# A change to a kernel

A Trainium2 kernel in raw Bass. Each change is traced through the code before it is run; then its result is given, and at the end why.

## The inputs

From the reference program:

~~~python
D_MODEL = 2048
BATCH = 1
SEQ = 256
DEPTH = 1
CHUNK = 64
MIX_WIDTH = D_MODEL
GLA_HEADS = 4
GLA_DV = MIX_WIDTH // 2 // GLA_HEADS
GLA_DK = GLA_DV // 2
GLA_GATE_RANK = 16
GLA_TAU = 16.0
RET_HEADS = 4
RET_DV = MIX_WIDTH // 2 // RET_HEADS
RET_DK = RET_DV
ROPE_BASE = 10000.0
PEER_HEADS = 8
PEER_NKEYS = 128
PEER_N = PEER_NKEYS * PEER_NKEYS
PEER_QDIM = 256
PEER_TOPK = 16
PEER_TOKEN_BLOCK = 128
LN_EPS = 1e-5
DEEPNORM_ALPHA = (2 * DEPTH) ** 0.25
DEEPNORM_BETA = (8 * DEPTH) ** -0.25
PROJ_SIZES = (GLA_HEADS * GLA_DK, GLA_HEADS * GLA_DK, GLA_HEADS * GLA_DV, GLA_HEADS * GLA_DV, GLA_GATE_RANK,
              RET_HEADS * RET_DK, RET_HEADS * RET_DK, RET_HEADS * RET_DV, RET_HEADS * RET_DV)
PROJ_COLS = sum(PROJ_SIZES)
VALUE_SLOTS = (2, 7)
kernel_name = "hybrid_gla_retention_peer_block"
_drawn_inputs = setup_inputs
def setup_inputs(seed: int = 0) -> dict:
    key = jax.random.key(seed)
    ks = jax.random.split(key, 16)
    f32 = jnp.float32
    def nrm(k, shape, scale):
        return jax.random.normal(k, shape, f32) * scale
    col_scale = jnp.concatenate([jnp.full((n,), DEEPNORM_BETA if i in VALUE_SLOTS else 1.0, f32)
                                 for i, n in enumerate(PROJ_SIZES)])
    return {
        "x": nrm(ks[0], (BATCH, SEQ, D_MODEL), 1.0),
        "w_in": nrm(ks[1], (DEPTH, D_MODEL, PROJ_COLS), D_MODEL ** -0.5) * col_scale,
        "w_gla_gate_up": nrm(ks[2], (DEPTH, GLA_GATE_RANK, GLA_HEADS * GLA_DK), GLA_GATE_RANK ** -0.5),
        "b_gla_gate": nrm(ks[3], (DEPTH, GLA_HEADS * GLA_DK), 0.1),
        "gla_norm_g": 1.0 + nrm(ks[4], (DEPTH, GLA_HEADS * GLA_DV), 0.02),
        "ret_norm_g": 1.0 + nrm(ks[5], (DEPTH, RET_HEADS * RET_DV), 0.02),
        "w_out": nrm(ks[6], (DEPTH, MIX_WIDTH, D_MODEL), MIX_WIDTH ** -0.5 * DEEPNORM_BETA),
        "ln1_g": 1.0 + nrm(ks[7], (DEPTH, D_MODEL), 0.02),
        "ln1_b": nrm(ks[8], (DEPTH, D_MODEL), 0.02),
        "w_peer_q": nrm(ks[9], (DEPTH, D_MODEL, PEER_HEADS * PEER_QDIM), D_MODEL ** -0.5),
        "peer_subkeys": nrm(ks[10], (DEPTH, PEER_HEADS, 2, PEER_NKEYS, PEER_QDIM // 2), (PEER_QDIM // 2) ** -0.5),
        "peer_u": nrm(ks[11], (DEPTH, PEER_N, D_MODEL), D_MODEL ** -0.5),
        "peer_v": nrm(ks[12], (DEPTH, PEER_N, D_MODEL), DEEPNORM_BETA),
        "ln2_g": 1.0 + nrm(ks[13], (DEPTH, D_MODEL), 0.02),
        "ln2_b": nrm(ks[14], (DEPTH, D_MODEL), 0.02),
    }
def setup_inputs(seed=0):
    import zlib
    import numpy as np
    out = dict(_drawn_inputs(seed))
    spreads = {}
    factors = {'gla_norm_g': 3.24, 'ret_norm_g': 3.302, 'ln2_g': 2.781, 'ln2_b': 2.788}
    for name, (base, spread) in spreads.items():
        noise = np.random.default_rng([zlib.crc32(name.encode()), seed]).standard_normal(out[name].shape)
        drawn = base * np.exp(spread * noise) if base else spread * noise
        out[name] = jnp.asarray(drawn.astype(out[name].dtype))
    for name, factor in factors.items():
        out[name] = (out[name] * factor).astype(out[name].dtype)
    return out
~~~

## The kernel

This version passes the check below. Parts that the changes do not touch are left out, as marked.

~~~python
import numpy as np
from contextlib import ExitStack
import concourse.bass as bass
from concourse import mybir
F32 = mybir.dt.float32
F32R = mybir.dt.float32r
U32 = mybir.dt.uint32
ALU = mybir.AluOpType
ACT = mybir.ActivationFunctionType
AX = mybir.AxisListType
P = 128
T, D = 256, 2048
TT, KT = T // P, D // P
# ... lines 14 to 16 left out
RH, RDK, RDV = 4, 256, 256
RANK = 16
PH, NK, TOPK = 8, 128, 16
COL = 512
EPS = 1e-5
ALPHA = 2 ** 0.25
LOW = -3.0e38
GQ, GV, GLR = 0, 1024, 3072
RQ, RV = GLR + RANK, GLR + RANK + 2048
U_PICK, U_TURN, U_SPREAD = 25, 51, 64
# ... lines 27 to 32 stand in the diff
A_END, V_END, B_END, O_END, Q_END = 6, 10, 14, 18, 22
STEPS = 8
VRING = 8
LEAD = 3
RING, HI_RING = 8, 4
# ... lines 38 to 41 left out
def constants():
# ... lines 43 to 45 left out
    half = RDK // 2
    inv = np.float32(10000.0) ** (-np.arange(half, dtype=np.float32) / np.float32(half))
# ... lines 48 to 62 left out
def build(nc, x, w_in, w_up, b_gate, gla_g, ret_g, w_out, ln1_g, ln1_b, w_q, subkeys, peer_u, peer_v,
          ln2_g, ln2_b, keep_c, mix_c, out):
    ctx = ExitStack()
    with ctx:
        sem = lambda name: ctx.enter_context(nc.semaphore(name))
        base = -(-nc.sbuf_base // 64) * 64
        K = 1024
        def at(name, off, shape, dt=F32):
            return nc.alloc_sbuf_tensor_at(name, shape, dt, offset=base + off)
        BIG, HT, WRK, CST = 0, 128 * K, 160 * K, 200 * K
# ... lines 73 to 100 left out
        ln1g_sb, ln1b_sb = at("ln1g_sb", BIG + 48 * K, [P, D]), at("ln1b_sb", BIG + 56 * K, [P, D])
# ... lines 102 to 114 left out
        sel_ab = at("sel_ab", BIG + 120 * K, [P, 2, TT * PH, TOPK], U32)
        sel_f = at("sel_f", BIG + 122 * K, [P, 2, TT * PH, TOPK])
        ijg = at("ijg", BIG + 124 * K, [P, 3, TT, P])
        u_raw = [at(f"u_raw{s}", off, [P, 4 * COL]) for s, off in enumerate((WRK, WRK + 8 * K, BIG + 64 * K))]
        u_t = at("u_t", WRK + 16 * K, [P, UR, 4 * P])
        u_lo = at("u_lo", WRK + 16 * K, [P, UR, 4 * P], F32R)
        u_hi = at("u_hi", WRK + 28 * K, [P, UR, 4 * P], F32R)
# ... lines 122 to 126 left out
        pick_tmp = at("pick_tmp", BIG + 112 * K, [P, 4, P])
        pick_at = at("pick_at", BIG + 114 * K, [P, 2, P], U32)
        cross_sb = [at("cross_early", CST + 2560, [P, T]), at("cross_late", CST + 6656, [P, T])]
        HALF = D // 2
        v_raw = at("v_raw", WRK, [P, VRING, HALF])
        v_lo = at("v_lo", WRK, [P, VRING, HALF], F32R)
# ... lines 133 to 142 stand in the diff
        sp_w = at("sp_w", CST + 6144, [P, P])
        sp_rows = at("sp_rows", HT + 16 * K, [P, S_CHUNK, FAR])
        far_sum = at("far_sum", WRK + 32 * K, [P, FAR])
        ln2g_sb = at("ln2g_sb", WRK + 32 * K, [P, D])
        ln2b_sb = at("ln2b_sb", BIG, [P, D])
        h1_dram = nc.dram_tensor("h1_dram", [T, D], F32, kind="Internal").ap()
        NEAR = P * (P // 2) * P
        act_dram = nc.dram_tensor("act_dram", [2 * NEAR, 1], F32, kind="Internal").ap()
        act_near = act_dram[0:NEAR].rearrange("(j n) o -> j (n o)", j=P)
        act_far = act_dram[NEAR:2 * NEAR].rearrange("(i j t) o -> i j (t o)", j=P, t=P)
        at_dram = nc.dram_tensor("at_dram", [P, 2 * P], U32, kind="Internal").ap()
        gate_dram = nc.dram_tensor("gate_dram", [P, P], F32, kind="Internal").ap()
# ... lines 155 to 182 left out
        def tile_w(half, il):
            return act_w[:, half, :, bass.ds(il, 1), :].rearrange("p q o t -> p q (o t)")
        def by_four(row):
            return row.rearrange("p (q t) -> p q t", t=4)
# ... lines 187 to 190 left out
        keep_in, mix_in, glrw_in, wup_in = sem("keep_in"), sem("mix_in"), sem("glrw_in"), sem("wup_in")
        wup_zero, glr_half = sem("wup_zero"), sem("glr_half")
        x_in = [sem(f"x_in{i}") for i in range(4)]
        x_half, raw_half, hi_half, lo_half = sem("x_half"), sem("raw_half"), sem("hi_half"), sem("lo_half")
        raw_in = [sem(f"raw_in{i}") for i in range(RING)]
        step_free, hi_done, lo_done, acc_free = sem("step_free"), sem("hi_done"), sem("lo_done"), sem("acc_free")
        tr_done, tr_hi, tr_lo = sem("tr_done"), sem("tr_hi"), sem("tr_lo")
        glrw_hi, glrw_lo, glr_done, glrT_done, logit_done = (sem(n) for n in ("glrw_hi", "glrw_lo", "glr_done", "glrT_done", "logit_done"))
        logsig_act, b_done, decay_act, decay_d, decay_done = (sem(n) for n in ("logsig_act", "b_done", "decay_act", "decay_d", "decay_done"))
        lvl_diff, lvl_exp, lvl_ready, lvl_mm, lvl_acc = (sem(n) for n in ("lvl_diff", "lvl_exp", "lvl_ready", "lvl_mm", "lvl_acc"))
        far_sb, lvl_free, o_mm, o_norm = sem("far_sb"), sem("lvl_free"), sem("o_mm"), sem("o_norm")
        rot_done, rs_mm, ra_done, ro_mm, ro_norm = (sem(n) for n in ("rot_done", "rs_mm", "ra_done", "ro_mm", "ro_norm"))
        sig_done, stat_done, rstd_done, gains_in = (sem(n) for n in ("sig_done", "stat_done", "rstd_done", "gains_in"))
        x2_in, ln1_in, y_half, h1_out, h1_in, h1_made = (sem(n) for n in ("x2_in", "ln1_in", "y_half", "h1_out", "h1_in", "h1_made"))
        ln1_rows_in = sem("ln1_rows_in")
        n_block = sem("n_block")
        busy_rows = sem("busy_rows")
        sk_in, sk_mm, sk_sb, score_mm, score_sb = (sem(n) for n in ("sk_in", "sk_mm", "sk_sb", "score_mm", "score_sb"))
        soft_d, soft_e, ijg_done, ijg_mm, ijg_sb = (sem(n) for n in ("soft_d", "soft_e", "ijg_done", "ijg_mm", "ijg_sb"))
        u_in = [sem(f"u_in{s}") for s in range(3)]
        ut_done, uhi_done, ulo_done, uparts_free, gelu_done, gelu_free = (
            sem(n) for n in ("ut_done", "uhi_done", "ulo_done", "uparts_free", "gelu_done", "gelu_free"))
        cross_done, u_sum = sem("cross_done"), sem("u_sum")
        iota_done, ones_done, hot_done, spread_mm, spread_free = sem("iota_done"), sem("ones_done"), sem("hot_done"), sem("spread_mm"), sem("spread_free")
        v_in = [sem(f"v_in{i}") for i in range(4)]
        v_hi_done, m_hi_done, v_lo_done, v_free, sum_done = sem("v_hi_done"), sem("m_hi_done"), sem("v_lo_done"), sem("v_free"), sem("sum_done")
        tok_in, picks_done, picks_out, picks_in = sem("tok_in"), sem("picks_done"), sem("picks_out"), sem("picks_in")
        near_out, far_done = sem("near_out"), sem("far_done")
        far_out = [sem(f"far_out{s}") for s in range(2)]
        act_in = [sem(f"act_in{s}") for s in range(2)]
# ... lines 221 to 227 stand in the diff
        wq_rows = w_q[0].rearrange("(q f l) n -> q l f n", q=4, f=KT)
        u_rows = peer_u[0].rearrange("(i b l) (q d) -> i q l b d", b=4, l=32, q=4)
        v_rows = peer_v[0].rearrange("(i j) d -> i j d", j=P)
        def raw_count(g):
            return 16 * (g + 1) if not isinstance(g, int) or g < O_END else 16 * O_END + 64 * (g + 1 - O_END)
        def used(g, k=STEPS - 1):
            return RING + STEPS * g + k + 1
# ... lines 235 to 238 left out
        def _(sp):
            def load_step(g, k, w, col):
                sp.wait_ge(step_free, STEPS * g + k + 1)
                sp.dma_start(raw[:, k, :].rearrange("p (k n) -> p k n", k=2), w_rows(w, k)[:, :, bass.ds(col, COL)]).then_inc(raw_in[k], 16)
            def load(g, w, col):
                for k in range(STEPS):
# ... lines 245 to 262 left out
            with nc.allow_non_contiguous_dma(reason="two constants a token"):
                sp.dma_start(tok[:], keep_c[:, 2 * P:2 * P + 2]).then_inc(tok_in, 16)
            load(1, win, GQ + COL)
            sp.dma_start(mixc[:], mix_c).then_inc(mix_in, 16)
            with sp.Fori(2, A_END) as g:
                load(g, win, RQ + (g - 2) * COL)
            for g in range(A_END, B_END):
                half, first = divmod(g - A_END, 4)
                load(g, win, (GV if first < 2 else RV) + 2 * COL * half + COL * (first % 2))
                if g == V_END + 1:
                    sp.wait_ge(ro_mm, RH)
                    sp.dma_start(x_again[:], x[0].rearrange("(a p) d -> p a d", p=P)).then_inc(x2_in, 16)
                    with nc.allow_non_contiguous_dma(reason="2 x 2048 values, one channel a partition"):
                        for n, w in enumerate((ln1_g, ln1_b)):
                            for q in range(4):
                                sp.dma_start(ln_rows[32 * q:32 * q + 32, n, :], w[0].rearrange("(q f l) -> q l f", q=4, f=KT)[q]).then_inc(ln1_in, 16)
                if g == A_END + 2:
# ... lines 280 to 291 stand in the diff
                    sp.wait_ge(step_free, STEPS * g + k + 1)
                    for q in range(4):
                        sp.dma_start(raw[32 * q:32 * q + 32, k, :].rearrange("p (k n) -> p k n", k=2),
                                     wq_rows[q][:, 2 * k:2 * k + 2, col:col + COL]).then_inc(raw_in[k], 16)
                if g == O_END + 1:
# ... lines 297 to 300 left out
            def load_u(i, s):
                for q in range(4):
                    sp.dma_start(u_raw[s][32 * q:32 * q + 32, :].rearrange("p (b d) -> p b d", b=4),
                                 u_rows[bass.ds(i, 1), q].rearrange("i l b d -> l (i b) d")).then_inc(u_in[s], 16)
# ... lines 305 to 316 left out
            def far_store(n, s):
                sp.wait_ge(far_done, n + 1)
                sp.dma_start(act_far[bass.ds(n, 1)].rearrange("i j t -> (i j) t"), far_act[:, s, :]).then_inc(far_out[s], 16)
# ... lines 320 to 328 left out
            sp.sem_inc(v_free, VRING)
            def load_v(i, s):
                sp.dma_start(v_raw[:, 2 * s:2 * s + 2, :].rearrange("p a b -> p (a b)"), v_rows[bass.ds(i, 1)].rearrange("i j d -> j (i d)")).then_inc(v_in[s], 16)
            for s in range(2):
                sp.wait_ge(ut_done, 4 * (P - 1) + 4 * s)
                load_v(s, s)
                far_store(P // 2 - 4 + s, s)
            sp.wait_ge(uparts_free, UR + 4 * P)
            for s in range(2, 4):
                load_v(s, s)
            for s in range(2):
                far_store(P // 2 - 2 + s, s)
            with sp.Fori(1, P // 8 + 1) as ii:
# ... lines 342 to 374 stand in the diff
                sp.dma_start(out[0, a * P:(a + 1) * P, c], h1_again[:, a, c]).then_inc(out_done, 16)
            for b in range(2):
                store(0, b, y_done, b + 1)
            for b in range(2):
                store(0, 2 + b, y_pool, b + 1)
# ... lines 380 to 383 left out
        def act_turn(act, use, c):
            act.wait_ge(tr_done, use * 8 + c + 1)
            act.activation(xT_hi[:, 2 * c:2 * c + 2, :].rearrange("p a b -> p (a b)"), bank(4 + c % 4), ACT.Copy).then_inc(tr_hi, 1)
        def act_scaled_turn(act, c):
# ... lines 388 to 392 left out
            act.activation(xT_hi[:, 2 * c:2 * c + 2, :].rearrange("p a b -> p (a b)"), bank(4 + c % 4), ACT.Copy).then_inc(tr_hi, 1)
        @block.scalar
        def _(act):
            def hi_steps(g, ks):
                for k in ks:
                    act.wait_ge(raw_in[k], raw_count(g))
                    act.wait_ge(step_free, used(g, k - HI_RING))
                    act.activation(w_hi[:, k % HI_RING, :], raw[:, k, :], ACT.Copy).then_inc(hi_done, 1)
            def evac_n(g, dst, tile):
                act.wait_ge(step_free, used(g))
                act.activation(dst[:, tile:tile + 4, :], bank(2 * (g % 2), 2).rearrange("p (a b) -> p a b", a=4), ACT.Copy).then_inc(acc_free, 1)
            def evac_t(g):
                act.wait_ge(step_free, used(g))
                act.activation(proj_v[:, :, (g - A_END) * COL:(g - A_END + 1) * COL], ps[:, 2 * (g % 2):2 * (g % 2) + 2, :], ACT.Copy).then_inc(acc_free, 1)
# ... lines 407 to 426 left out
            act.activation(w_hi[:, 0, 0:COL], raw[:, 0, 0:COL], ACT.Copy).then_inc(hi_half, 1)
            act_turn(act, 0, 0)
            act.wait_ge(raw_in[0], 16)
            act.activation(w_hi[:, 0, COL:2 * COL], raw[:, 0, COL:2 * COL], ACT.Copy).then_inc(hi_done, 1)
# ... lines 431 to 437 left out
            act.activation(glr_both[:], glr_raw[:], ACT.Copy).then_inc(glrw_hi, 1)
# ... lines 439 to 442 left out
            act.activation(glr_x[0:STACK, :], bank(4)[0:STACK, T:2 * T], ACT.Copy).then_inc(glr_half, 1)
# ... lines 444 to 506 left out
            def u_high(ii, j, fs):
                for f in fs:
                    act.wait_ge(ut_done, ii * 24 + 4 * j + f + 1)
                    act.activation(u_hi[:, slot(j, f), :], u_t[:, slot(j, f), :], ACT.Copy).then_inc(uhi_done, 1)
            def cross(ii, j, late):
                act.wait_ge(uparts_free, ii * 24 + 4 * j + UR + 4)
                act.activation(cross_sb[late][:], u_bank(j)[:, T:2 * T], ACT.Copy).then_inc(cross_done, 1)
            def gelu(ii, j, far):
                act.wait_ge(u_sum, ii * 6 + j + 1)
                z = u_bank(j)[:, 0:T]
                if far:
                    if not isinstance(ii, int) or ii * 6 + j >= P // 2 + 2:
                        act.wait_ge(far_out[j % 2], 16 * (ii * 3 + j // 2 - P // 4))
                    act.activation(far_act[:, j % 2, :], z[:, P:T], ACT.Gelu).then_inc(far_done, 1)
                act.activation(u_bank(j)[:, T:2 * T] if far else tile_w(0, ii * 6 + j), z if far else by_four(z), ACT.Gelu).then_inc(gelu_done, 1)
# ... lines 522 to 526 left out
            def ones(n):
                act.activation(act_w[:, 1, 4 * n:4 * n + 4].rearrange("p q (a i) t -> p (q a) (i t)", i=P // 4), iota.unsqueeze(1).to_broadcast([P, 8, P]),
                               ACT.Copy, bias=1.0, scale=0.0).then_inc(ones_done, 1)
# ... lines 530 to 537 left out
            act.activation(iota_ps, iota, ACT.Copy).then_inc(iota_done, 1)
# ... lines 539 to 546 left out
            for i in range(U_TURN // 6 * 6, U_SPREAD + 2):
                u_tile(i // 6, i % 6, 1)
                if i == U_TURN + 1:
                    act.wait_ge(ijg_mm, 1)
                    act.activation(pick_i[:], bank(4)[:, 0:T], ACT.Copy).then_inc(ijg_sb, 1)
                    act.wait_ge(picks_done, 1)
                    act.dma_start(at_dram, pick_at[:].rearrange("p s k -> p (s k)")).then_inc(picks_out, 16)
                    act.dma_start(gate_dram, ijg[:, 2, 1, :]).then_inc(picks_out, 16)
                elif U_TURN + 1 < i < U_TURN + 10:
                    if i == U_TURN + 2:
                        act.wait_ge(picks_out, 32)
                    ones(2 * (i - U_TURN - 2))
                    ones(2 * (i - U_TURN - 2) + 1)
            for j in range(6):
                u_tile(U_SPREAD // 6 + 1, j, 1, far=True)
                if j < 4:
                    if j == 0:
                        act.wait_ge(gelu_done, P // 2)
                    act.dma_start(act_near[:, 2 * K * j:2 * K * (j + 1)],
                                  act_w[:, 0, P // 4 + 8 * j:P // 4 + 8 * (j + 1)].rearrange("p q i t -> p (q i t)")).then_inc(near_out, 16)
            with act.Fori(U_SPREAD // 6 + 2, P // 6) as ii:
# ... lines 568 to 573 left out
            def v_first(s):
                act.wait_ge(v_in[s], 16)
                act.wait_ge(uparts_free, UR + 4 * (P - 1) + 2 * s + 1)
                act.activation(v_hi[:, 2 * s, :], v_raw[:, 2 * s, :], ACT.Copy).then_inc(v_hi_done, 1)
                act.wait_ge(spread_free, P - U_SPREAD)
                act.activation(by_four(m_hi[:, s, :]), tile_w(0, s), ACT.Copy).then_inc(m_hi_done, 1)
                if s:
                    cross(P // 6, 1, 1)
# ... lines 582 to 602 stand in the diff
                v_high(0, s, 0)
            with act.Fori(1, P // 8) as ii:
# ... lines 605 to 615 stand in the diff
                               bias=shift[:, a:a + 1], scale=rstd[:, a:a + 1]).then_inc(n_done, 1)
            act.wait_ge(last_in, 64)
            for b in range(4):
                act.wait_ge(bank_read, b + 1)
                act.activation(bank(b), ln2g_sb[:, b * COL:(b + 1) * COL], ACT.Copy).then_inc(gain_ps, 1)
            for b in (2, 3):
                last_scaled(0, b, 1)
            for b in range(3):
                act.wait_ge(bank_read, 5 + b)
                act.activation(bank(4 + b), ln2b_sb[:, b * COL:(b + 1) * COL], ACT.Copy).then_inc(shift_ps, 1)
# ... lines 626 to 629 left out
        def norm_apply(dve, o, gain, shift, a, done):
            dve.scalar_tensor_tensor(o, o, mv[:, a, 0:1], gain, ALU.subtract, ALU.mult)
            dve.drain()
            dve.scalar_tensor_tensor(o, o, rstd[:, a:a + 1], shift, ALU.mult, ALU.add).then_inc(done, 1)
        def part(row, f0, n):
            return row.rearrange("p (q f l) -> p q f l", q=4, f=KT)[:, :, f0:f0 + n, :]
        def turn_lo(dve, use, c):
            dve.wait_ge(tr_hi, use * 8 + c + 1)
            sl = slice(2 * c, 2 * c + 2)
            dve.tensor_tensor(xT_lo[:, sl, :].rearrange("p a b -> p (a b)"), bank(4 + c % 4),
                              xT_hi[:, sl, :].rearrange("p a b -> p (a b)").bitcast(F32), ALU.subtract).then_inc(tr_lo, 1)
        @block.vector
        def _(dve):
            def w_low(k, done):
                dve.tensor_tensor(w_lo[:, k, 0:COL], raw[:, k, 0:COL], w_hi[:, k, 0:COL].bitcast(F32), ALU.subtract).then_inc(done, 1)
# ... lines 645 to 655 left out
            dve.tensor_tensor(glr_both[:, :, LOW_ROW:STACK], glr_raw[:, :, 0:RANK], glr_both[:, :, 0:RANK].bitcast(F32), ALU.subtract).then_inc(glrw_lo, 1)
# ... lines 657 to 673 left out
            dve.tensor_tensor(chunks(lvl_q), chunks(b_cum)[:, :, CH - 1:CH].to_broadcast([P, GH * NCH, CH]), chunks(b_cum), ALU.subtract).then_inc(decay_d, 1)
# ... lines 675 to 687 left out
            dve.tensor_tensor(q_far[:, :, 2:4, :].rearrange("p h c n -> p h (c n)"), q_far[:, :, 0:2, :].rearrange("p h c n -> p h (c n)"),
                              whole(1).to_broadcast([P, GH, 2 * CH]), ALU.mult).then_inc(decay_done, 1)
            dve.drain()
            masks = mc("masks").rearrange("p (l n) -> p l n", l=LEVELS + 1)
            def gather(n):
# ... lines 693 to 695 left out
                if n == 0:
                    dve.tensor_tensor(a8, s, masks[:, LEVELS:LEVELS + 1, :].to_broadcast([P, 8, P]), ALU.mult).then_inc(lvl_free, 1)
# ... lines 698 to 704 left out
            def rotate(g):
                dve.wait_ge(step_free, used(g))
                both = bank(2 * (g % 2), 2).rearrange("p (h s t) -> p h s t", h=2, s=2)
                dst = proj_n[:, 4 * g:4 * g + 4, :].rearrange("p (h s) t -> p h s t", s=2)
# ... lines 709 to 815 left out
            def ln1_block(f0, n, a):
                dve.wait_ge(ln_rstd, 1 + a)
                dve.tensor_scalar(in_perm(n_perm[:, a, :], f0, n), part(y_sb[:, a, :], f0, n), mv[:, a, 0:1], rstd[:, a:a + 1],
                                  ALU.subtract, ALU.mult).then_inc(n_block, 1)
            dve.wait_ge(y_half, 1)
            y_last(0)
            dve.wait_ge(step_free, used(O_END - 1))
# ... lines 823 to 828 left out
            turn_lo(dve, 2, 0)
            for a in range(TT):
                ln1_block(8, 4, a)
            turn_lo(dve, 2, 1)
            for a in range(TT):
# ... lines 834 to 840 stand in the diff
            for a in range(TT):
                dve.tensor_tensor(h1_rows[:, a, :], h1_rows[:, a, :], ln1b_sb[:], ALU.add).then_inc(h1_made, 1)
            def u_quarter(ii, j, f, three=False):
                s = j % 3 if three else j % 2
                if f == 0:
                    if three:
                        before = 2 * (ii - 1) + j // 3 + 3 * (s < 2)
                    elif isinstance(ii, int) and ii == 0:
# ... lines 849 to 852 left out
                dve.wait_ge(uparts_free, ii * 24 + 4 * j + f + 1)
# ... lines 854 to 893 left out
            def route_split():
# ... lines 895 to 900 left out
                dve.tensor_tensor(tops[:], tops[:], gmax[:].unsqueeze(2).to_broadcast([P, TT * PH, TOPK]), ALU.subtract).then_inc(soft_d, 1)
# ... lines 902 to 949 left out
            def place_picks():
# ... lines 951 to 966 left out
                dve.tensor_tensor(pick_at[:, 0, :], far, near, ALU.add).then_inc(picks_done, 1)
# ... lines 968 to 994 left out
            def weigh(ii, j):
# ... lines 996 to 999 left out
                dve.tensor_tensor(w, w, by_four(u_bank(j)[:, T:2 * T]), ALU.mult).then_inc(gelu_free, 1)
# ... lines 1001 to 1022 left out
            dve.wait_ge(near_out, 64)
            with dve.Fori(16, P // 6) as ii:
# ... lines 1025 to 1033 left out
            def row_add(n, c):
                dve.drain()
                dve.wait_ge(row_in[c], n * 16 + 16)
                dve.scalar_tensor_tensor(far_sum[:], sp_rows[:, c, :], sp_w[:, bass.ds(n * S_CHUNK + c, 1)], far_sum[:], ALU.mult, ALU.add).then_inc(row_added, 1)
            def weights(n, h, size):
# ... lines 1039 to 1058 stand in the diff
            for s in range(1, 4):
                v_low(0, s, 0)
            dve.memset(far_sum[:], 0.0)
            dve.wait_ge(picks_in, 32)
            for s in range(4):
                v_low(1, s, 0)
            def v_low_added(ii, h, half, size=S_CHUNK):
                n = ii - S_FIRST
                weights(n, h, size)
                for s in range(4):
                    v_low(ii, s, half, added=[(n, c) for c in range(size) if c * 4 // S_CHUNK == s])
            with dve.Fori(S_FIRST // 2, P // 16) as i2:
                for h in range(2):
                    v_low_added(i2 * 2 + h, h, 0)
            with dve.Fori(P // 16, (S_FIRST + S_END) // 2 - 1) as i2:
                for h in range(2):
                    v_low_added(i2 * 2 + h, h, 1)
            v_low_added(S_FIRST + S_END - 2, 0, 1)
            v_low_added(S_FIRST + S_END - 1, 1, 1, P - (S_END - 1) * S_CHUNK)
            dve.wait_ge(h1_in, 64)
            dve.drain()
            far = h1_again[:, 1, D - FAR:]
            dve.scalar_tensor_tensor(far, far, float(ALPHA), far_sum[:], ALU.mult, ALU.add).then_inc(far_added, 1)
# ... lines 1082 to 1089 stand in the diff
                if (a, b) != (1, 3):
                    dve.wait_ge(sum_done, 4 * a + b + 1)
                    n = HALF - FAR if (a, b) == (1, 2) else COL
                    o = h1_again[:, a, b * COL:b * COL + n]
                    dve.scalar_tensor_tensor(o, o, float(ALPHA), bank(4 * a + b)[:, 0:n], ALU.mult, ALU.add).then_inc(bank_read, 1)
# ... lines 1095 to 1101 left out
            def last_shift(a):
                dve.wait_ge(ln_rstd, 3 + a)
                dve.scalar_tensor_tensor(shift[:, a:a + 1], mv[:, a, 0:1], -1.0, rstd[:, a:a + 1], ALU.mult, ALU.mult).then_inc(shift_done, 1)
            def last_apply(a, b):
                c = slice(b * COL, (b + 1) * COL)
                dve.wait_ge(gain_ps, b + 1)
                if a:
                    dve.wait_ge(shift_ps, b + 1)
# ... lines 1110 to 1126 left out
        def _(pool):
            def lo_steps(g, ks):
                for k in ks:
                    pool.wait_ge(hi_done, STEPS * g + k + 1)
                    pool.tensor_tensor(w_lo[:, k, :], raw[:, k, :], w_hi[:, k % HI_RING, :].bitcast(F32), ALU.subtract).then_inc(lo_done, 1)
# ... lines 1132 to 1134 left out
            def head_power(n):
                pool.wait_ge(stat_done, n + 1)
                half = lambda t: t.rearrange("p (a h) -> p a h", a=TT)[:, :, 4 * n:4 * n + 4]
                pool.tensor_tensor(half(rstd), half(var16), half(power), ALU.pow).then_inc(rstd_done, 1)
            for k in range(2):
                pool.wait_ge(hi_done, k + 1)
                pool.tensor_tensor(w_lo[:, k, COL:2 * COL], raw[:, k, COL:2 * COL], w_hi[:, k, COL:2 * COL].bitcast(F32), ALU.subtract).then_inc(lo_done, 1)
# ... lines 1142 to 1150 left out
            lo_steps(V_END + 2, range(2, STEPS))
            with pool.Fori(B_END - 1, O_END) as g:
                lo_steps(g, range(STEPS))
            lo_steps(O_END, range(2))
            for a in range(TT):
                ln_power(1 + a, slice(a, a + 1))
            pool.wait_ge(n_block, 10)
            lo_steps(O_END, range(2, STEPS))
            with pool.Fori(O_END + 1, Q_END) as g:
                lo_steps(g, range(STEPS))
            def u_low(ii, n):
                r = n % UR
                pool.wait_ge(uhi_done, ii * 24 + n + 1)
                pool.tensor_tensor(u_lo[:, r, :], u_t[:, r, :], u_hi[:, r, :].bitcast(F32), ALU.subtract).then_inc(ulo_done, 1)
            with pool.Fori(0, P // 6) as ii:
                for n in range(24):
# ... lines 1167 to 1198 stand in the diff
                pool.tensor_tensor(o, o, ln2g_sb[:, c], ALU.mult)
                pool.drain()
                pool.tensor_tensor(o, o, ln2b_sb[:, c], ALU.add).then_inc(y_pool, 1)
            ln_power(3, slice(0, 1))
            last_rest(0, 2, 1)
            ln_power(4, slice(1, 2))
# ... lines 1205 to 1207 left out
        def _(pe):
# ... lines 1209 to 1228 left out
            def steps_n(g, ks=range(STEPS), between=None):
                for k in ks:
# ... lines 1231 to 1234 left out
                    else:
                        pe.wait_ge(lo_done, STEPS * g + k + 1)
# ... lines 1237 to 1247 left out
            def steps_t(g, ks=range(STEPS)):
                for k in ks:
                    if k == 0:
                        acc_wait(g)
                    pe.wait_ge(lo_done, STEPS * g + k + 1)
# ... lines 1253 to 1401 left out
            pe.wait_ge(acc_free, freed(O_END))
# ... lines 1403 to 1405 left out
            def query_scores(n):
                pe.wait_ge(acc_free, freed(O_END + n + 2))
# ... lines 1408 to 1414 left out
            pe.sem_inc(uparts_free, UR)
# ... lines 1416 to 1428 left out
            def u_tile(ii, j, begun=True, spreads=False, first=False, weighed=True):
# ... lines 1430 to 1435 left out
                for f in range(4):
# ... lines 1437 to 1445 left out
                    ins.then_inc(uparts_free, 1)
# ... lines 1447 to 1468 left out
            with pe.Fori(U_UNROLL // 6, P // 6) as ii:
                for j in range(6):
                    u_tile(ii, j, spreads=True)
            for j in range(2):
# ... lines 1473 to 1481 stand in the diff
                        ins = pe.matmul(bank(4 * a + 2 * h + c)[:, 0:n], m, v[:, c * COL:c * COL + n], start=start and p == 0, stop=stop and p == 2)
                return ins
            def v_begin():
                pe.wait_ge(gelu_free, P - U_SPREAD - 2)
                for a in (1, 0):
                    if a == 0:
                        pe.wait_ge(gelu_free, P - U_SPREAD)
                    for h in range(2):
                        if a:
                            pe.wait_ge(v_lo_done, h + 1)
                        ins = v_products(0, h, a, start=True)
                        if a == 0:
                            ins.then_inc(v_free, 1)
            def v_tile(i, s):
                for h in range(2):
                    pe.wait_ge(v_lo_done, 2 * i + h + 1)
                    for a in range(TT):
                        ins = v_products(s, h, a)
                    ins.then_inc(v_free, 1)
            pe.wait_ge(spread_free, P - U_SPREAD)
            v_begin()
            for i in range(1, 4):
                v_tile(i, i)
            with pe.Fori(1, P // 4 - 1) as ii:
                for s in range(4):
# ... lines 1507 to 1516 stand in the diff
def kernel(**inputs):
    import concourse.bacc as bacc
    from concourse.bass_utils import run_bass_kernel_spmd
    nc = bacc.Bacc("TRN2", target_bir_lowering=False, num_devices=1)
# ... lines 1521 to 1526 left out
    args.append(nc.dram_tensor("out_0", (1, T, D), F32, kind="ExternalOutput").ap())
# ... lines 1528 to 1530 left out
~~~

## The check

Each version is built for the chip and then run in the instruction-level simulator with its race detector on. The run must end, and the outputs must be finite and agree with the reference within bounds. A version can fail by a data race, a semaphore race, a deadlock, NaN or inf, wrong values, a read of memory that it has not written, or a refusal by the build. The simulator fills memory that was never written with NaN and refuses most reads of bytes that still belong to an earlier tile.

## Change 1, to the kernel above

~~~diff
--- before.py
+++ after.py
@@ -27,6 +27,7 @@
 FAR = 768
 S_CHUNK, S_FIRST = 5, 2
 S_END = -(-P // S_CHUNK)
+LN2_TURN = P // 4 - 3
 UR = 6
 U_UNROLL = 72
 U_TWO = 48
@@ -133,10 +134,10 @@
         v_hi = at("v_hi", HT, [P, 4, HALF], F32R)
         m_hi = at("m_hi", CST + 2560, [P, 2, T], F32R)
         m_lo = at("m_lo", CST, [P, 2, T], F32R)
-        v_hi4 = at("v_hi4", BIG + 32 * K, [P, 8, HALF], F32R)
+        v_hi_end, v_hi_late = at("v_hi_end", HT + 16 * K, [P, 4, HALF], F32R), at("v_hi_late", BIG + 48 * K, [P, 4, HALF], F32R)
         m_hi4, m_lo4 = at("m_hi4", BIG + 8 * K, [P, 4, T], F32R), at("m_lo4", BIG + 12 * K, [P, 4, T], F32R)
-        v_late_raw = at("v_late_raw", HT + 16 * K, [P, 4, HALF])
-        v_late_lo = at("v_late_lo", HT + 16 * K, [P, 4, HALF], F32R)
+        v_late_raw = at("v_late_raw", BIG + 32 * K, [P, 4, HALF])
+        v_late_lo = at("v_late_lo", BIG + 32 * K, [P, 4, HALF], F32R)
         h1_again = at("h1_again", BIG + 16 * K, [P, TT, D])
         sp_at = at("sp_at", CST + 4608, [P, 2, P], U32)
         sp_gate = at("sp_gate", CST + 5632, [P, P])
@@ -221,7 +222,7 @@
         row_in = [sem(f"row_in{s}") for s in range(S_CHUNK)]
         row_added, far_added = sem("row_added"), sem("far_added")
         last_in, y_done, y_pool, out_done = sem("last_in"), sem("y_done"), sem("y_pool"), sem("out_done")
-        v_late, bank_read, gain_ps, shift_ps, shift_done, n_done = (sem(n) for n in ("v_late", "bank_read", "gain_ps", "shift_ps", "shift_done", "n_done"))
+        v_late, late_hi, late_lo, bank_read, gain_ps, shift_ps, shift_done, n_done = (sem(n) for n in ("v_late", "late_hi", "late_lo", "bank_read", "gain_ps", "shift_ps", "shift_done", "n_done"))
         ln_stat, ln_rstd = sem("ln_stat"), sem("ln_rstd")
         win = w_in[0]
         w_rows = lambda w, k: w[2 * k * P:2 * (k + 1) * P, :].rearrange("(k p) n -> p k n", p=P)
@@ -280,12 +281,16 @@
                     sp.wait_ge(lvl_acc, LEVELS)
                     sp.dma_start(gains[:, 0:D // 2], gla_g[0:1, :].to_broadcast([P, D // 2])).then_inc(gains_in, 16)
                     sp.dma_start(gains[:, D // 2:], ret_g[0:1, :].to_broadcast([P, D // 2])).then_inc(gains_in, 16)
-            with sp.Fori(B_END, O_END) as g:
+            with sp.Fori(B_END, O_END - 1) as g:
                 load(g, w_out[0], (g - B_END) * COL)
+            half_row = lambda h: slice(h * HALF, (h + 1) * HALF)
+            for k in range(STEPS):
+                load_step(O_END - 1, k, w_out[0], (O_END - 1 - B_END) * COL)
+                if k % 2:
+                    dst, row, c = (ln1g_sb, ln1_g, half_row(k // 2)) if k < 4 else (ln1b_sb, ln1_b, half_row(k // 2 - 2))
+                    sp.dma_start(dst[:, c], row[0:1, c].to_broadcast([P, HALF])).then_inc(ln1_rows_in, 16)
             sp.wait_ge(acc_free, freed(B_END + 1))
             sp.dma_start(sk_raw[:], subkeys[0].rearrange("h s k d -> k (h s) d")).then_inc(sk_in, 16)
-            sp.dma_start(ln1g_sb[:], ln1_g[0:1, :].to_broadcast([P, D])).then_inc(ln1_rows_in, 16)
-            sp.dma_start(ln1b_sb[:], ln1_b[0:1, :].to_broadcast([P, D])).then_inc(ln1_rows_in, 16)
             for g in range(O_END, Q_END):
                 col = (g - O_END) * COL
                 for k in range(STEPS):
@@ -342,33 +347,32 @@
                 for s in range(4):
                     sp.wait_ge(v_free, ii * 8 + 2 * s + 2)
                     load_v(ii * 4 + s, s)
-            half_row = lambda h: slice(h * HALF, (h + 1) * HALF)
             def beside(n):
                 if n < 4:
                     a, c = n // 2, half_row(n % 2)
                     sp.dma_start(h1_again[:, a, c], h1_dram[a * P:(a + 1) * P, c]).then_inc(h1_in, 16)
                 elif n < 6:
                     sp.dma_start(ln2b_sb[:, half_row(n - 4)], ln2_b[0:1, half_row(n - 4)].to_broadcast([P, HALF])).then_inc(last_in, 16)
-            for ii in range(P // 8 + 1, P // 8 + 3):
+                elif n < 10:
+                    t, h = divmod(n - 6, 2)
+                    sp.dma_start(v_late_raw[:, n - 6, :], v_rows[P - 2 + t][:, half_row(h)]).then_inc(v_late, 16)
+            for ii in range(P // 8 + 1, P // 8 + 4):
                 for s in range(4):
                     sp.wait_ge(v_free, ii * 8 + 2 * s + 2)
                     load_v(ii * 4 + s, s)
                     beside((ii - P // 8 - 1) * 4 + s)
-            with sp.Fori(P // 8 + 3, P // 4 - 2) as ii:
+            with sp.Fori(P // 8 + 4, P // 4 - 3) as ii:
                 for s in range(4):
                     sp.wait_ge(v_free, ii * 8 + 2 * s + 2)
                     load_v(ii * 4 + s, s)
-            sp.wait_ge(far_added, 1)
-            for h in range(2):
-                sp.dma_start(ln2g_sb[:, half_row(h)], ln2_g[0:1, half_row(h)].to_broadcast([P, HALF])).then_inc(last_in, 16)
-            for s in range(4):
-                sp.wait_ge(v_free, (P // 4 - 2) * 8 + 2 * s + 2)
-                load_v(P - 8 + s, s)
-                if s >= 2:
-                    sp.dma_start(v_late_raw[:, 2 * s - 4:2 * s - 2, :].rearrange("p a b -> p (a b)"), v_rows[P - 4 + s].rearrange("j d -> j d")).then_inc(v_late, 16)
-            for s in range(2):
-                sp.wait_ge(v_free, (P // 4 - 1) * 8 + 2 * s + 2)
-                load_v(P - 4 + s, s)
+            for ii in range(P // 4 - 3, P // 4):
+                for s in range(4 if ii < P // 4 - 1 else 2):
+                    sp.wait_ge(v_free, ii * 8 + 2 * s + 2)
+                    load_v(ii * 4 + s, s)
+                if ii == LN2_TURN:
+                    sp.wait_ge(far_added, 1)
+                    for h in range(2):
+                        sp.dma_start(ln2g_sb[:, half_row(h)], ln2_g[0:1, half_row(h)].to_broadcast([P, HALF])).then_inc(last_in, 16)
             def store(a, b, done, n):
                 c = slice(b * COL, (b + 1) * COL)
                 sp.wait_ge(done, n)
@@ -582,21 +586,20 @@
                     gelu(P // 6, 1, True)
                 act.wait_ge(uparts_free, UR + 4 * (P - 1) + 2 * s + 2)
                 act.activation(v_hi[:, 2 * s + 1, :], v_raw[:, 2 * s + 1, :], ACT.Copy).then_inc(v_hi_done, 1)
-            def v_high(ii, s, half, last=False):
-                vh = [v_hi4[:, 2 * s + h, :] if last else v_hi[:, 2 * (s % 2) + h, :] for h in range(2)]
-                raw_v = [v_late_raw[:, 2 * s - 4 + h, :] if last and s >= 2 else v_raw[:, 2 * s + h, :] for h in range(2)]
-                if last and s >= 2:
-                    act.wait_ge(v_late, 32)
-                else:
-                    act.wait_ge(v_in[s], ii * 16 + 16)
-                if not last:
-                    act.wait_ge(v_free, ii * 8 + 2 * s + 5)
-                act.activation(vh[0], raw_v[0], ACT.Copy).then_inc(v_hi_done, 1)
-                if not last:
-                    act.wait_ge(v_free, ii * 8 + 2 * s + 6)
-                act.activation(by_four(m_hi4[:, s, :] if last else m_hi[:, s % 2, :]),
-                               tile_w(half, ii * 4 + s - P // 2 * half), ACT.Copy).then_inc(m_hi_done, 1)
-                act.activation(vh[1], raw_v[1], ACT.Copy).then_inc(v_hi_done, 1)
+            def m_high(dst, i, half, done):
+                act.activation(by_four(dst), tile_w(half, i - P // 2 * half), ACT.Copy).then_inc(done, 1)
+            def v_high(ii, s, half):
+                act.wait_ge(v_in[s], ii * 16 + 16)
+                act.wait_ge(v_free, ii * 8 + 2 * s + 5)
+                act.activation(v_hi[:, 2 * (s % 2), :], v_raw[:, 2 * s, :], ACT.Copy).then_inc(v_hi_done, 1)
+                act.wait_ge(v_free, ii * 8 + 2 * s + 6)
+                m_high(m_hi[:, s % 2, :], ii * 4 + s, half, m_hi_done)
+                act.activation(v_hi[:, 2 * (s % 2) + 1, :], v_raw[:, 2 * s + 1, :], ACT.Copy).then_inc(v_hi_done, 1)
+            def v_high_late(t):
+                act.wait_ge(v_late, 64)
+                for h in range(2):
+                    act.activation(v_hi_late[:, 2 * t + h, :], v_late_raw[:, 2 * t + h, :], ACT.Copy).then_inc(late_hi, 1)
+                m_high(m_hi4[:, 2 + t, :], P - 2 + t, 1, late_hi)
             for s in range(2):
                 v_first(s)
             for s in range(2, 4):
@@ -605,11 +608,20 @@
                 for s in range(4):
                     v_high(ii, s, 0)
             act.wait_ge(gelu_free, P - U_SPREAD)
-            with act.Fori(P // 8, P // 4 - 1) as ii:
+            with act.Fori(P // 8, P // 4 - 2) as ii:
                 for s in range(4):
                     v_high(ii, s, 1)
             for s in range(4):
-                v_high(P // 4 - 1, s, 1, last=True)
+                v_high(P // 4 - 2, s, 1)
+                if s % 2 == 0:
+                    v_high_late(s // 2)
+            act.wait_ge(far_added, 1)
+            for s in range(2):
+                act.wait_ge(v_in[s], P // 4 * 16)
+                act.activation(v_hi_end[:, 2 * s, :], v_raw[:, 2 * s, :], ACT.Copy).then_inc(v_hi_done, 1)
+                m_high(m_hi4[:, s, :], P - 4 + s, 1, m_hi_done)
+            for s in range(2):
+                act.activation(v_hi_end[:, 2 * s + 1, :], v_raw[:, 2 * s + 1, :], ACT.Copy).then_inc(v_hi_done, 1)
             def last_scaled(a, b, n):
                 act.wait_ge(shift_done, n)
                 act.activation(h1_again[:, a, b * COL:(b + 1) * COL], h1_again[:, a, b * COL:(b + 1) * COL], ACT.Identity,
@@ -834,7 +846,7 @@
                 ln1_block(12, 4, a)
             for c in range(2, 8):
                 turn_lo(dve, 2, c)
-            dve.wait_ge(ln1_rows_in, 32)
+            dve.wait_ge(ln1_rows_in, 64)
             for a in range(TT):
                 dve.tensor_tensor(part(h1_rows[:, a, :], 0, KT), in_perm(n_perm[:, a, :], 0, KT), part(ln1g_sb[:], 0, KT), ALU.mult)
             dve.drain()
@@ -1039,20 +1051,22 @@
                 k = slice(n * S_CHUNK, n * S_CHUNK + size) if isinstance(n, int) else bass.ds(n * S_CHUNK, size)
                 dve.wait_ge(act_in[h], (n - h) * (8 * S_CHUNK) + 16 * S_CHUNK if size == S_CHUNK else (n - h) * (8 * S_CHUNK) + 16 * size)
                 dve.tensor_tensor(sp_w[:, k], sp_w[:, k], sp_gate[:, k], ALU.mult)
-            def v_low(ii, s, half, last=False, added=()):
-                vh = [v_hi4[:, 2 * s + h, :] if last else v_hi[:, 2 * (s % 2) + h, :] for h in range(2)]
-                mh, ml = (m_hi4[:, s, :], m_lo4[:, s, :]) if last else (m_hi[:, s % 2, :], m_lo[:, s % 2, :])
-                late = last and s >= 2
-                raw_v, lo_v = ((v_late_raw if late else v_raw), (v_late_lo if late else v_lo))
-                n = 2 * s - 4 if late else 2 * s
+            def m_low(ml, mh, i, half, done):
+                dve.tensor_tensor(by_four(ml), tile_w(half, i - P // 2 * half), by_four(mh.bitcast(F32)), ALU.subtract).then_inc(done, 1)
+            def v_low(ii, s, half, added=()):
                 dve.wait_ge(v_hi_done, ii * 8 + 2 * s + 1)
-                dve.tensor_tensor(lo_v[:, n, :], raw_v[:, n, :], vh[0].bitcast(F32), ALU.subtract)
+                dve.tensor_tensor(v_lo[:, 2 * s, :], v_raw[:, 2 * s, :], v_hi[:, 2 * (s % 2), :].bitcast(F32), ALU.subtract)
                 for chunk, c in added:
                     row_add(chunk, c)
                 dve.wait_ge(m_hi_done, ii * 4 + s + 1)
-                dve.tensor_tensor(by_four(ml), tile_w(half, ii * 4 + s - P // 2 * half), by_four(mh.bitcast(F32)), ALU.subtract).then_inc(v_lo_done, 1)
+                m_low(m_lo[:, s % 2, :], m_hi[:, s % 2, :], ii * 4 + s, half, v_lo_done)
                 dve.wait_ge(v_hi_done, ii * 8 + 2 * s + 2)
-                dve.tensor_tensor(lo_v[:, n + 1, :], raw_v[:, n + 1, :], vh[1].bitcast(F32), ALU.subtract).then_inc(v_lo_done, 1)
+                dve.tensor_tensor(v_lo[:, 2 * s + 1, :], v_raw[:, 2 * s + 1, :], v_hi[:, 2 * (s % 2) + 1, :].bitcast(F32), ALU.subtract).then_inc(v_lo_done, 1)
+            def v_low_late(t):
+                dve.wait_ge(late_hi, 3 * t + 3)
+                for h in range(2):
+                    dve.tensor_tensor(v_late_lo[:, 2 * t + h, :], v_late_raw[:, 2 * t + h, :], v_hi_late[:, 2 * t + h, :].bitcast(F32), ALU.subtract)
+                m_low(m_lo4[:, 2 + t, :], m_hi4[:, 2 + t, :], P - 2 + t, 1, late_lo)
             v_low(0, 0, 0)
             u_add(P // 6, 1, 1)
             weigh(P // 6, 1)
@@ -1082,8 +1096,17 @@
             for ii in range(S_FIRST + S_END, P // 4 - 1):
                 for s in range(4):
                     v_low(ii, s, 1)
-            for s in range(4):
-                v_low(P // 4 - 1, s, 1, last=True)
+                    if ii == P // 4 - 2 and s % 2 == 0:
+                        v_low_late(s // 2)
+            def low_end(h, s):
+                dve.wait_ge(v_hi_done, 2 * (P - 4) + 2 * h + s + 1)
+                return dve.tensor_tensor(v_lo[:, 2 * s + h, :], v_raw[:, 2 * s + h, :], v_hi_end[:, 2 * s + h, :].bitcast(F32), ALU.subtract)
+            for s in range(2):
+                low_end(0, s)
+                dve.wait_ge(m_hi_done, P - 4 + s + 1)
+                m_low(m_lo4[:, s, :], m_hi4[:, s, :], P - 4 + s, 1, v_lo_done)
+            for s in range(2):
+                low_end(1, s).then_inc(v_lo_done, 1)
             dve.wait_ge(last_in, 64)
             def last_bank(a, b):
                 c = slice(b * COL, (b + 1) * COL)
@@ -1167,32 +1190,33 @@
                     u_low(ii, n)
             for n in range(8):
                 u_low(P // 6, n)
-            def act_gather(n):
-                if n > 1:
+            def act_gather(k):
+                n = k // S_CHUNK
+                if k % S_CHUNK == 0 and n > 1:
                     pool.wait_ge(act_in[n % 2], 16 * S_CHUNK * (n // 2))
-                for k in range(n * S_CHUNK, min(P, (n + 1) * S_CHUNK)):
-                    pool.indirect_dma_start(sp_w[:, k:k + 1], None, act_dram, bass.IndirectOffsetOnAxis(ap=sp_at[:, 0, k:k + 1], axis=0)).then_inc(act_in[n % 2], 16)
-            def row_gather(n):
-                for k in range(n * S_CHUNK, min(P, (n + 1) * S_CHUNK)):
-                    c = k % S_CHUNK
-                    if n:
-                        pool.wait_ge(row_added, k - S_CHUNK + 1)
-                    pool.indirect_dma_start(sp_rows[:, c, :], None, peer_v[0], bass.IndirectOffsetOnAxis(ap=sp_at[:, 1, k:k + 1], axis=0), element_offset=D - FAR).then_inc(row_in[c], 16)
+                pool.indirect_dma_start(sp_w[:, k:k + 1], None, act_dram, bass.IndirectOffsetOnAxis(ap=sp_at[:, 0, k:k + 1], axis=0)).then_inc(act_in[n % 2], 16)
+            def row_gather(k):
+                c = k % S_CHUNK
+                if k >= S_CHUNK:
+                    pool.wait_ge(row_added, k - S_CHUNK + 1)
+                pool.indirect_dma_start(sp_rows[:, c, :], None, peer_v[0], bass.IndirectOffsetOnAxis(ap=sp_at[:, 1, k:k + 1], axis=0), element_offset=D - FAR).then_inc(row_in[c], 16)
             pool.wait_ge(spread_mm, P - U_SPREAD)
             pool.wait_ge(hot_done, P - U_SPREAD)
-            for s in range(2):
-                pool.wait_ge(far_out[s], 16 * P // 4)
             pool.dma_start(sp_at[:].rearrange("p s k -> p (s k)"), at_dram).then_inc(picks_in, 16)
             pool.dma_start(sp_gate[:], gate_dram).then_inc(picks_in, 16)
             pool.wait_ge(near_out, 64)
             pool.wait_ge(picks_in, 32)
             pool.wait_ge(uparts_free, UR + 4 * P)
-            act_gather(0)
-            act_gather(1)
-            for n in range(S_END):
-                row_gather(n)
-                if n + 2 < S_END:
-                    act_gather(n + 2)
+            for k in range(S_CHUNK):
+                row_gather(k)
+            for s in range(2):
+                pool.wait_ge(far_out[s], 16 * P // 4)
+            for k in range(2 * S_CHUNK):
+                act_gather(k)
+            for k in range(S_CHUNK, P):
+                row_gather(k)
+                if k + S_CHUNK < P:
+                    act_gather(k + S_CHUNK)
             def last_rest(a, b, n):
                 o, c = h1_again[:, a, b * COL:(b + 1) * COL], slice(b * COL, (b + 1) * COL)
                 pool.wait_ge(n_done, n)
@@ -1473,9 +1497,12 @@
                 u_tile(P // 6, j, spreads=True)
             def v_products(s, h, a, start=False, last=False, stop=False, cs=range(2)):
                 t = slice(a * P, (a + 1) * P)
-                mh, ml = (m_hi4[:, s, t], m_lo4[:, s, t]) if last else (m_hi[:, s % 2, t], m_lo[:, s % 2, t])
-                vh = v_hi4[:, 2 * s + h, :] if last else v_hi[:, 2 * (s % 2) + h, :]
-                vl = v_late_lo[:, 2 * s - 4 + h, :] if last and s >= 2 else v_lo[:, 2 * s + h, :]
+                if last:
+                    mh, ml, n = m_hi4[:, s, t], m_lo4[:, s, t], 2 * (s % 2) + h
+                    vh, vl = (v_hi_end[:, n, :], v_lo[:, n, :]) if s < 2 else (v_hi_late[:, n, :], v_late_lo[:, n, :])
+                else:
+                    mh, ml = m_hi[:, s % 2, t], m_lo[:, s % 2, t]
+                    vh, vl = v_hi[:, 2 * (s % 2) + h, :], v_lo[:, 2 * s + h, :]
                 for p, (m, v) in enumerate(((mh, vh), (mh, vl), (ml, vh))):
                     for c in cs if (a, h) != (1, 1) else (0,):
                         n = COL if (a, h) != (1, 1) else HALF - FAR
@@ -1507,10 +1534,12 @@
                     v_tile(ii * 4 + s, s)
             for a in range(TT):
                 for b in range(4 - a):
-                    for s in range(4):
-                        if a == 0 and b % 2 == 0:
-                            pe.wait_ge(v_lo_done, 2 * (P - 4 + s) + b // 2 + 1)
-                        ins = v_products(s, b // 2, a, last=True, stop=s == 3, cs=(b % 2,))
+                    for s in (2, 3, 0, 1):
+                        if a == b == 0 and s >= 2:
+                            pe.wait_ge(late_lo, s - 1)
+                        elif a == 0 and b % 2 == 0 and s < 2:
+                            pe.wait_ge(v_lo_done, 2 * (P - 4) + b + s + 1)
+                        ins = v_products(s, b // 2, a, last=True, stop=s == 1, cs=(b % 2,))
                     ins.then_inc(sum_done, 1)
 _INS = ["x", "w_in", "w_gla_gate_up", "b_gla_gate", "gla_norm_g", "ret_norm_g", "w_out", "ln1_g", "ln1_b",
         "w_peer_q", "peer_subkeys", "peer_u", "peer_v", "ln2_g", "ln2_b"]
~~~

### Trace

1. The hunks, in diff order.
- `LN2_TURN` = 29.
- `v_hi4` is replaced by `v_hi_end` (HT+16K, 16 KiB) and `v_hi_late` (BIG+48K). `v_late_raw`/`v_late_lo` move to BIG+32K.
- New semaphores `late_hi` and `late_lo`.
- SP: group 17 is unrolled with four ln1 half-row loads between its steps. The two loads after `freed(B_END + 1)` go.
- SP: `beside` gains n = 6..9, the late rows. The final v loads and the ln2_g turn are rewritten.
- ACT: `m_high`, a smaller `v_high`, `v_high_late`, and a new end over `v_hi_end`.
- DVE: `ln1_rows_in` 64, `m_low`, `v_low_late`, `low_end`.
- Pool: gathers go one k at a time. The `far_out` waits move from before the `sp_at`/`sp_gate` DMAs to after the first five row gathers.
- PE: the last tiles run in order 2, 3, 0, 1 with new waits.

2. ln1 rows. k = 1, 3 load `ln1g_sb` halves 0, 1 and k = 5, 7 load `ln1b_sb` halves 0, 1. Four loads give 64, matching `wait_ge(ln1_rows_in, 64)`. The first follows step_free 8·17+2 = 138. With the ring credit of 8, steps through (16,1) are finished, so groups 14 and 15 have been multiplied. The old guard also had step (16,7) and `freed(B_END + 1)`. The earlier owner of BIG+48K..64K is in lines left out, so no fault can be shown.

3. Late rows. `act_w` has q = 64, i = 64, t = 4: `act_near` takes 2048 columns from 8 q, and 8·64·4 = 2048. Each half is 64 KiB, so the two halves fill BIG 0..128K. `v_late_raw` is in half 0. Load n = 6 comes at ii = 18, s = 2, after v_free ≥ 150. Minus the credit of 8, that is 142 increments, tiles 0..70. Tiles 0..63 are the last users of half 0, through ACT, DVE and PE. The near store reads q 32..63, exactly BIG+32K..64K. DVE's `wait_ge(near_out, 64)` precedes its later v work, then `v_lo_done`, PE and `v_free` carry the order to SP. This closes.

4. Does the late path count correctly? Four loads give `v_late` 64, and ACT waits for all 64. `v_high_late(0)` raises `late_hi` to 3 and `v_high_late(1)` to 6. DVE waits for 3t+3, then raises `late_lo` to 1 and 2. PE waits for s-1 = 1 and 2. Slots 2t+h equal `2 * (s % 2) + h` for s = 2, 3. ACT and DVE both insert late work after s = 0 and s = 2 of ii = 30. No cycle appears.

5. End tiles. Tiles 0..123 leave `v_hi_done` 248, `m_hi_done` 124 and `v_lo_done` 248. ACT then gives 249, 250 for h = 0 and 251, 252 for h = 1; `low_end` waits for 248+2h+s+1, the same numbers. `v_lo_done` becomes 249, 250, 251, 252. PE waits for 249, 250 at b = 0 and 251, 252 at b = 2. `stop` falls on s = 1, the last visited. `v_in[0]` and `v_in[1]` reach 32·16 = 512.

6. Does `v_hi_end` overwrite live `sp_rows`? `sp_rows` takes 5·768·4 = 15360 bytes at HT+16K. ACT waits for `far_added`, raised after the last `row_add`, and each `row_add` waited for its `row_in`. SP's wait at ii = 29 cannot block: its loads there need v_free 240, tiles through 115, and DVE raises `far_added` after ii = 27, before ii = 28. ln2b and ln2g total `last_in` 64.

7. Gather order. Activations 0..9 are issued, then k+5 beside row k. For k = 5..122 this adds 10..127, so none is missing. Row k needs `row_added` k-4, in an earlier chunk whose activations are already issued. Chunk n waits for chunk n-2 on its own semaphore, so DVE's counts stay exact. Early row gathers write HT+16K after `uparts_free` 518, when the u products are finished. The far part of `act_dram` is still read only after both `far_out` waits.

8. Do the moved `far_out` waits also guard SBUF? `far_out` ends SP's DMA read of `far_act`. The old order had both waits before
`pool.dma_start(sp_at[:]...)` and `pool.dma_start(sp_gate[:]...)`.
Now, after the `u_low` loops, only `spread_mm` and `hot_done` stand before them. Neither says that far stores 60..63 have read `far_act`, nor that ACT has written its last value. The address of `far_act` is in lines left out, so the free space must be counted.

9. `far_act` holds two rows of 128 fp32, 1024 bytes. In the late u phase:
- BIG is full with `act_w`.
- WRK is 8K+8K for two `u_raw`, 12K for `u_t` and 12K for `u_hi`: 40K, full.
- HT's 32K is taken by the hi and lo transposed activations, 16·256·4 each.
- CST starts at 200K. The Trainium skill's SBUF page gives about 208 KiB usable, so about 8 KiB remains.

10. Within CST, `m_hi` takes 2560..4608. `v_first(1)` writes `m_hi[:, 1]` and afterwards calls `gelu(P // 6, 1, True)`, which writes `far_act` slot 1. ACT's `m_hi[:, 0]` write has no wait for slot 0's final store. `m_lo` takes 0..2048, and `v_low` has no `far_out` wait. `cross_late` takes 6656..7680. The gap 2048..2560 has 512 bytes, as does 7680..8192. What remains is 4608..6656: `sp_at` 4608..5632, `sp_gate` 5632..6144, `sp_w` 6144..6656. `sp_w` alone has 512 bytes. A 1024-byte buffer there must touch `sp_at` or `sp_gate`.

11. Could another edge order them? `hot_done` and `spread_mm` come from DVE and PE. `v_first` shows m_hi for the spread tiles ready on `spread_free` before the last far gelu, so the last spread does not imply that gelu. SP's far store is a DMA on another queue, and the DMA page says only the full completion count orders dependent transfers. The waits for `near_out`, `picks_in` and `uparts_free` stand after the two DMAs. Nothing printed closes this. The old placement also fits: `near_out`, purely a DRAM guard, stood after the `sp_at` load, while `far_out` stood before it.

12. Weighing. Counts, slots and gather order close. The ln1 move is undecided because its layout is left out. The strongest suspicion is the `sp_at`/`sp_gate` load with the `far_out` waits removed from in front of it, landing on `far_act` while ACT may write it or SP's store may read it. It rests on an address inferred by elimination and on the usable-space figure, so it is likely rather than certain. The forecast is a data race in SBUF.

Verdict before the run: it fails with a data race (chance of passing: 42 in 100).

### Result

The version failed with a data race.

~~~text
RaceCondition: Single-core race (core 0)
WRITE(sp_gate_125) without proper synchronization with prior op WRITE(far_act_106) which is Activation instruction #1115, but this WRITE is only synchronized with Activation instructions through #1111. The current op is SDMA packets on SWDGE queue 0 (qPoolDynamic) engines 0,1,2,3,4,5,6,7,8,9,10,11,12,13,14,15 (#1 on engine 0).
Prior Instruction I-2754 : ACT Activation wait:S[far_out0]>=496 out=[dt.float32@far_act_106_set:[[256, 128], [1, 128]]] in=[dt.float32@ps_set+128:[[4096, 128], [1, 128]], 0, 1, 0] func=ActivationFunctionType.Gelu  update:S[far_done]++1
Current Instruction I-7266 :  PL DMACopy out=[dt.float32@sp_gate_125_set:[[128, 128], [1, 128]]] in=[dt.float32@gate_dram_set:[[128, 128], [1, 128]]] queue=qPoolDynamic mode=Copy oob_is_err=True cce_op=AluOpType.bypass single_packet=False ant_dge_precooked=False  update:S[picks_in]+=16
~~~

## Trying a fix

Steps 8 to 11 found this: `sp_gate_125`, loaded under `picks_in`, overwrites `far_act_106` while ACT is synchronized only through #1111 and the `ACT.Gelu` is #1115. Of the two loads, only the gate load needs the `far_out` waits; `sp_at` likely lies clear of `far_act`, so the early row gathers can stay.

~~~diff
--- before.py
+++ after.py
@@ -1204,7 +1204,6 @@
             pool.wait_ge(hot_done, P - U_SPREAD)
             pool.dma_start(sp_at[:].rearrange("p s k -> p (s k)"), at_dram).then_inc(picks_in, 16)
-            pool.dma_start(sp_gate[:], gate_dram).then_inc(picks_in, 16)
             pool.wait_ge(near_out, 64)
-            pool.wait_ge(picks_in, 32)
+            pool.wait_ge(picks_in, 16)
             pool.wait_ge(uparts_free, UR + 4 * P)
             for k in range(S_CHUNK):
@@ -1212,4 +1211,5 @@
             for s in range(2):
                 pool.wait_ge(far_out[s], 16 * P // 4)
+            pool.dma_start(sp_gate[:], gate_dram).then_inc(picks_in, 16)
             for k in range(2 * S_CHUNK):
                 act_gather(k)
~~~

Both `far_out` counts of 512 now end every read of `far_act` before the gate load. Pool waits for 16, the full `sp_at` load; the gate's increment follows that wait, and DVE still waits for 32 before it uses `sp_gate`. The far stores do not depend on that DVE wait, so no cycle appears. The risk is that `far_act` also touches `sp_at`; a slot-0 write hitting `sp_gate` points to 5632..6656, clear of it. A later hidden fault weighs less. Chance of passing: 85 in 100.

The patched version passed the check.

The run confirms the order for the checker; the patched version was not run on a chip. The patch cures the fault and keeps the early row gathers. It gives up only the early `sp_gate` load. In the try, "ACT is synchronized only through #1111" is false: the `sp_gate` write is what is synchronized with Activation through #1111. Placing `sp_at` clear of `far_act` guessed at a left-out address.

## Why change 1 failed

The `far_out` waits did at least two jobs before the change: they ordered the DRAM gathers after the far stores, and they guarded SBUF that `sp_gate` shares with `far_act`. Change 1 moved them below the `sp_gate` load, so the second of these jobs was no longer done. The deciding rule, that overlapping writes from different engines or queues need an ordering edge, comes from the message.

A chip has the same missing order. The Trainium skill's overview page calls unsynced concurrent access to the same memory a real hazard, so damage is possible there, depending on timing (not run).

The trace in hindsight. Steps 8 to 11 decided it: the waits removed from in front of the two loads, then the space count. The address of `far_act` was on a left-out line, so the space count rested on elimination; the message confirms `sp_gate` with slot 0 of `far_act`. `sp_gate` starts at 5632, so slot 0 meeting it needs a start above 5120. The patched version still loads `sp_at` early, which leaves that half of the suspicion unsupported. Its pass also settles, for the checker, the ln1 move left undecided in step 2, and agrees with the closures in steps 3 to 7.

To carry over. When a semaphore wait is moved later past a DMA or another instruction, check the bytes that instruction reads and writes against every buffer whose use the wait covered, in SBUF as well as in DRAM. Where they overlap, at least one side writes and the two are on different engines or queues, another edge must order the two.
